# Post-norm sum of squares: the last feature block moves from the Vector engine's running sum to a second accumulating TensorE column sum

A Trainium2 kernel in raw Bass, reviewed for correctness before it was run.

## The reference

~~~python
import math
import jax, jax.numpy as jnp
from jax import lax
import numpy as np
D_MODEL = 1024
BATCH = 1
SEQ = 512
DEPTH = 1
HEAD_DIM = 64
Q_BLOCK = 128
NSA_Q_HEADS = 8
NSA_KV_GROUPS = 2
NSA_HPG = NSA_Q_HEADS // NSA_KV_GROUPS
CMP_BLOCK = 32
CMP_STRIDE = 16
CMP_HIDDEN = 4 * HEAD_DIM
SLC_BLOCK = 64
N_SELECT = 16
N_LOCAL_FORCED = 2
WIN = 512
DIL_PATTERNS = ((128, 1), (512, 4), (2048, 16))
DIL_HPG = 4
DIL_HEADS = DIL_HPG * len(DIL_PATTERNS)
REL_BUCKETS = 32
REL_MAX_DIST = 2048
N_HEADS_TOTAL = NSA_Q_HEADS + DIL_HEADS
D_FF = 2816
EPS = 1e-6
NEG = -1e30
BIG = 1e30
NSA_Q_W = NSA_Q_HEADS * HEAD_DIM
NSA_KV_W = NSA_KV_GROUPS * HEAD_DIM
DIL_W = DIL_HEADS * HEAD_DIM
PROJ_WIDTHS = (NSA_Q_W, NSA_KV_W, NSA_KV_W, NSA_KV_W, NSA_KV_W, NSA_KV_W, NSA_KV_W,
               3 * NSA_Q_HEADS, DIL_W, DIL_W, DIL_W, D_MODEL, D_MODEL)
PROJ_WIDTH = sum(PROJ_WIDTHS)
BRANCH_A_W = NSA_Q_W
BRANCH_B_W = DIL_HPG * HEAD_DIM
kernel_name = "hybrid_nsa_dilated_macaron_block"
def rms_norm(x, g):
    xf = x.astype(jnp.float32)
    y = xf * lax.rsqrt(jnp.mean(xf * xf, axis=-1, keepdims=True) + EPS)
    return (y * g.astype(jnp.float32)).astype(x.dtype)
def swiglu(x, w_gu, w_down):
    g, u = jnp.split(x @ w_gu, 2, axis=-1)
    return (jax.nn.silu(g) * u) @ w_down
def t5_bucket(dist):
    max_exact = REL_BUCKETS // 2
    d = jnp.maximum(dist, 0)
    df = jnp.maximum(d, max_exact).astype(jnp.float32)
    large = max_exact + (jnp.log(df / max_exact) / math.log(REL_MAX_DIST / max_exact)
                         * (REL_BUCKETS - max_exact)).astype(jnp.int32)
    large = jnp.minimum(large, REL_BUCKETS - 1)
    return jnp.where(d < max_exact, d, large)
def masked_softmax(s, mask):
    s = jnp.where(mask, s, NEG)
    m = jnp.max(s, axis=-1, keepdims=True)
    p = jnp.where(mask, jnp.exp(s - m), 0.0)
    den = jnp.sum(p, axis=-1, keepdims=True)
    probs = p / jnp.maximum(den, 1e-30)
    lse = m[..., 0] + jnp.log(jnp.maximum(den[..., 0], 1e-30))
    return probs, lse
def nsa_attention(q, k_cmp, v_cmp, k_slc, v_slc, k_win, v_win, gates,
                  pos_k, w1_k, w2_k, pos_v, w1_v, w2_v, rel_tab):
    B_, S_, H, dh = q.shape
    G, hpg = NSA_KV_GROUPS, NSA_HPG
    scale = dh ** -0.5
    dtype = q.dtype
    n_cmp = (S_ - CMP_BLOCK) // CMP_STRIDE + 1
    blk_idx = np.arange(n_cmp)[:, None] * CMP_STRIDE + np.arange(CMP_BLOCK)[None, :]
    cmp_end = jnp.asarray(blk_idx[:, -1], jnp.int32)
    def compress(a, pos, w1, w2):
        blocks = a[:, blk_idx] + pos[None, None, :, None, :]
        blocks = blocks.transpose(0, 1, 3, 2, 4).reshape(B_, n_cmp, G, CMP_BLOCK * dh)
        return (jax.nn.silu(blocks @ w1) @ w2).transpose(0, 2, 1, 3)
    kc = compress(k_cmp, pos_k, w1_k, w2_k)
    vc = compress(v_cmp, pos_v, w1_v, w2_v)
    n_slc = S_ // SLC_BLOCK
    n_sel = min(N_SELECT, n_slc)
    slc_start = np.arange(n_slc) * SLC_BLOCK
    overlap = (blk_idx[:, :1] < slc_start[None] + SLC_BLOCK) & (blk_idx[:, -1:] >= slc_start[None])
    cmp_to_slc = jnp.asarray(overlap, jnp.float32)
    slc_ids = jnp.arange(n_slc, dtype=jnp.int32)
    qg = q.reshape(B_, S_, G, hpg, dh).transpose(0, 2, 3, 1, 4)
    gg = gates.reshape(B_, S_, G, hpg, 3).transpose(0, 2, 3, 1, 4)
    ks = k_slc.transpose(0, 2, 1, 3)
    vs = v_slc.transpose(0, 2, 1, 3)
    kw = jnp.pad(k_win.transpose(0, 2, 1, 3), ((0, 0), (0, 0), (WIN, 0), (0, 0)))
    vw = jnp.pad(v_win.transpose(0, 2, 1, 3), ((0, 0), (0, 0), (WIN, 0), (0, 0)))
    tab = rel_tab.reshape(REL_BUCKETS, G, hpg)
    tab_g = tab.transpose(1, 0, 2)
    g_ids = jnp.arange(G)[None, :, None, None]
    gather_rows = jax.vmap(jax.vmap(lambda a, i: a[i]))
    n_wk = WIN + Q_BLOCK
    dist_w = np.arange(Q_BLOCK)[:, None] + WIN - np.arange(n_wk)[None, :]
    band_w = jnp.asarray((dist_w >= 0) & (dist_w < WIN))
    bias_w = tab[t5_bucket(jnp.asarray(dist_w, jnp.int32))].transpose(2, 3, 0, 1)
    def chunk(c):
        t0 = c * Q_BLOCK
        t = t0 + jnp.arange(Q_BLOCK, dtype=jnp.int32)
        qc = lax.dynamic_slice_in_dim(qg, t0, Q_BLOCK, axis=3)
        gc = lax.dynamic_slice_in_dim(gg, t0, Q_BLOCK, axis=3)
        dist_c = t[:, None] - cmp_end[None, :]
        s_c = jnp.einsum('bghqd,bgkd->bghqk', qc, kc, preferred_element_type=jnp.float32) * scale
        s_c = s_c + tab[t5_bucket(dist_c)].transpose(2, 3, 0, 1)
        p_c, _ = masked_softmax(s_c, dist_c >= 0)
        o_c = jnp.einsum('bghqk,bgkd->bghqd', p_c.astype(dtype), vc)
        imp = jnp.einsum('bghqk,ks->bgqs', p_c, cmp_to_slc)
        rel = (t // SLC_BLOCK)[:, None] - slc_ids[None, :]
        forced = (slc_ids[None, :] == 0) | ((rel >= 0) & (rel < N_LOCAL_FORCED))
        score = jnp.where(forced, BIG, jnp.where(rel < 0, NEG, imp))
        _, sel = lax.top_k(score, n_sel)
        pos = (sel[..., None] * SLC_BLOCK + jnp.arange(SLC_BLOCK, dtype=jnp.int32))
        pos = pos.reshape(B_, G, Q_BLOCK, n_sel * SLC_BLOCK)
        pos_flat = pos.reshape(B_, G, Q_BLOCK * n_sel * SLC_BLOCK)
        k_sel = gather_rows(ks, pos_flat).reshape(B_, G, Q_BLOCK, n_sel * SLC_BLOCK, dh)
        v_sel = gather_rows(vs, pos_flat).reshape(B_, G, Q_BLOCK, n_sel * SLC_BLOCK, dh)
        dist_s = t[:, None] - pos
        bias_s = jnp.moveaxis(tab_g[g_ids, t5_bucket(dist_s)], -1, 2)
        s_s = jnp.einsum('bghqd,bgqkd->bghqk', qc, k_sel, preferred_element_type=jnp.float32) * scale + bias_s
        p_s, _ = masked_softmax(s_s, (dist_s >= 0)[:, :, None])
        o_s = jnp.einsum('bghqk,bgqkd->bghqd', p_s.astype(dtype), v_sel)
        kwc = lax.dynamic_slice_in_dim(kw, t0, n_wk, axis=2)
        vwc = lax.dynamic_slice_in_dim(vw, t0, n_wk, axis=2)
        kpos = t0 - WIN + jnp.arange(n_wk, dtype=jnp.int32)
        s_w = jnp.einsum('bghqd,bgkd->bghqk', qc, kwc, preferred_element_type=jnp.float32) * scale + bias_w
        p_w, _ = masked_softmax(s_w, band_w & (kpos >= 0)[None, :])
        o_w = jnp.einsum('bghqk,bgkd->bghqd', p_w.astype(dtype), vwc)
        return gc[..., 0:1] * o_c + gc[..., 1:2] * o_s + gc[..., 2:3] * o_w
    out = lax.map(chunk, jnp.arange(S_ // Q_BLOCK, dtype=jnp.int32))
    return out.transpose(1, 0, 4, 2, 3, 5).reshape(B_, S_, H * dh)
def strided_band_attention(q, k, v, rel_tab, steps, dilation):
    B_, S_, h, dh = q.shape
    L = S_ // dilation
    n_blk = -(-L // Q_BLOCK)
    Lp = n_blk * Q_BLOCK
    N = B_ * dilation
    def blocks(a):
        a = a.reshape(B_, L, dilation, h, dh).transpose(0, 2, 1, 3, 4).reshape(N, L, h, dh)
        a = jnp.pad(a, ((0, 0), (0, Lp - L), (0, 0), (0, 0)))
        return a.reshape(N, n_blk, Q_BLOCK, h, dh)
    def with_prev(a):
        prev = jnp.pad(a[:, :-1], ((0, 0), (1, 0), (0, 0), (0, 0), (0, 0)))
        return jnp.concatenate([prev, a], axis=2)
    qb = blocks(q)
    kk = with_prev(blocks(k))
    vv = with_prev(blocks(v))
    qi = np.arange(Q_BLOCK)[:, None]
    kj = np.arange(2 * Q_BLOCK)[None, :]
    dist = qi + Q_BLOCK - kj
    mask = ((dist >= 0) & (dist <= steps))[None] & \
        ((np.arange(n_blk)[:, None, None] > 0) | (kj[None] >= Q_BLOCK))
    bias = rel_tab[t5_bucket(jnp.asarray(dist * dilation, jnp.int32))].transpose(2, 0, 1)
    s = jnp.einsum('nbqhd,nbkhd->nbhqk', qb, kk, preferred_element_type=jnp.float32) * dh ** -0.5 + bias
    p, lse = masked_softmax(s, jnp.asarray(mask)[None, :, None])
    o = jnp.einsum('nbhqk,nbkhd->nbqhd', p.astype(v.dtype), vv).reshape(N, Lp, h, dh)[:, :L]
    lse = lse.transpose(0, 1, 3, 2).reshape(N, Lp, h)[:, :L]
    def unstride(a):
        return a.reshape((B_, dilation, L) + a.shape[2:]).swapaxes(1, 2).reshape((B_, S_) + a.shape[2:])
    return unstride(o), unstride(lse)
def dilated_attention(q, k, v, rel_tab):
    B_, S_, _, dh = q.shape
    outs, lses = [], []
    for g, (window, dilation) in enumerate(DIL_PATTERNS):
        hs = slice(g * DIL_HPG, (g + 1) * DIL_HPG)
        o, lse = strided_band_attention(q[:, :, hs], k[:, :, hs], v[:, :, hs], rel_tab[:, hs],
                                        window // dilation, dilation)
        outs.append(o)
        lses.append(lse)
    w = jax.nn.softmax(jnp.stack(lses), axis=0)
    o = jnp.sum(w[..., None] * jnp.stack(outs).astype(jnp.float32), axis=0).astype(q.dtype)
    return o.reshape(B_, S_, DIL_HPG * dh)
def setup_inputs(seed: int = 0) -> dict:
    key = jax.random.key(seed)
    ks = jax.random.split(key, 24)
    def w(k, shape, fan_in):
        return jax.random.normal(k, shape, jnp.float32) * fan_in ** -0.5
    def gain(k):
        return 1.0 + 0.05 * jax.random.normal(k, (DEPTH, D_MODEL), jnp.float32)
    L = DEPTH
    return {
        "x": jax.random.normal(ks[0], (BATCH, SEQ, D_MODEL), jnp.float32),
        "ffn1_norm_pre": gain(ks[1]),
        "ffn1_w_gu": w(ks[2], (L, D_MODEL, 2 * D_FF), D_MODEL),
        "ffn1_w_down": w(ks[3], (L, D_FF, D_MODEL), D_FF),
        "ffn1_norm_post": gain(ks[4]),
        "mix_norm_pre": gain(ks[5]),
        "w_in": w(ks[6], (L, D_MODEL, PROJ_WIDTH), D_MODEL),
        "cmp_pos_k": 0.1 * jax.random.normal(ks[7], (L, CMP_BLOCK, HEAD_DIM), jnp.float32),
        "cmp_w1_k": w(ks[8], (L, CMP_BLOCK * HEAD_DIM, CMP_HIDDEN), CMP_BLOCK * HEAD_DIM),
        "cmp_w2_k": w(ks[9], (L, CMP_HIDDEN, HEAD_DIM), CMP_HIDDEN),
        "cmp_pos_v": 0.1 * jax.random.normal(ks[10], (L, CMP_BLOCK, HEAD_DIM), jnp.float32),
        "cmp_w1_v": w(ks[11], (L, CMP_BLOCK * HEAD_DIM, CMP_HIDDEN), CMP_BLOCK * HEAD_DIM),
        "cmp_w2_v": w(ks[12], (L, CMP_HIDDEN, HEAD_DIM), CMP_HIDDEN),
        "w_branch_nsa": w(ks[13], (L, BRANCH_A_W, D_MODEL), BRANCH_A_W),
        "w_branch_dil": w(ks[14], (L, BRANCH_B_W, D_MODEL), BRANCH_B_W),
        "w_out": w(ks[15], (L, D_MODEL, D_MODEL), D_MODEL),
        "mix_norm_post": gain(ks[16]),
        "ffn2_norm_pre": gain(ks[17]),
        "ffn2_w_gu": w(ks[18], (L, D_MODEL, 2 * D_FF), D_MODEL),
        "ffn2_w_down": w(ks[19], (L, D_FF, D_MODEL), D_FF),
        "ffn2_norm_post": gain(ks[20]),
        "rel_bias": 0.1 * jax.random.normal(ks[21], (REL_BUCKETS, N_HEADS_TOTAL), jnp.float32),
    }
def reference(x, ffn1_norm_pre, ffn1_w_gu, ffn1_w_down, ffn1_norm_post, mix_norm_pre, w_in,
              cmp_pos_k, cmp_w1_k, cmp_w2_k, cmp_pos_v, cmp_w1_v, cmp_w2_v,
              w_branch_nsa, w_branch_dil, w_out, mix_norm_post,
              ffn2_norm_pre, ffn2_w_gu, ffn2_w_down, ffn2_norm_post, rel_bias):
    B_, S_, _ = x.shape
    split_idx = [int(i) for i in np.cumsum(PROJ_WIDTHS)[:-1]]
    def heads(a, n):
        return a.reshape(B_, S_, n, HEAD_DIM)
    for l in range(DEPTH):
        x = x + 0.5 * rms_norm(swiglu(rms_norm(x, ffn1_norm_pre[l]), ffn1_w_gu[l], ffn1_w_down[l]),
                               ffn1_norm_post[l])
        h = rms_norm(x, mix_norm_pre[l])
        (q_n, kc, vc, ksl, vsl, kwn, vwn, g_n, q_d, k_d, v_d, g_a, g_b) = jnp.split(h @ w_in[l], split_idx, axis=-1)
        y_nsa = nsa_attention(heads(q_n, NSA_Q_HEADS), heads(kc, NSA_KV_GROUPS), heads(vc, NSA_KV_GROUPS),
                              heads(ksl, NSA_KV_GROUPS), heads(vsl, NSA_KV_GROUPS),
                              heads(kwn, NSA_KV_GROUPS), heads(vwn, NSA_KV_GROUPS),
                              jax.nn.sigmoid(g_n).reshape(B_, S_, NSA_Q_HEADS, 3),
                              cmp_pos_k[l], cmp_w1_k[l], cmp_w2_k[l], cmp_pos_v[l], cmp_w1_v[l], cmp_w2_v[l],
                              rel_bias[:, :NSA_Q_HEADS])
        y_dil = dilated_attention(heads(q_d, DIL_HEADS), heads(k_d, DIL_HEADS), heads(v_d, DIL_HEADS),
                                  rel_bias[:, NSA_Q_HEADS:])
        merged = jax.nn.sigmoid(g_a) * (y_nsa @ w_branch_nsa[l]) + jax.nn.sigmoid(g_b) * (y_dil @ w_branch_dil[l])
        x = x + rms_norm(merged @ w_out[l], mix_norm_post[l])
        x = x + 0.5 * rms_norm(swiglu(rms_norm(x, ffn2_norm_pre[l]), ffn2_w_gu[l], ffn2_w_down[l]),
                               ffn2_norm_post[l])
    return x
_drawn_inputs = setup_inputs
def setup_inputs(seed=0):
    import zlib
    import numpy as np
    out = dict(_drawn_inputs(seed))
    spreads = {}
    factors = {'cmp_pos_k': 5.941, 'ffn2_norm_post': 3.745}
    for name, (base, spread) in spreads.items():
        noise = np.random.default_rng([zlib.crc32(name.encode()), seed]).standard_normal(out[name].shape)
        drawn = base * np.exp(spread * noise) if base else spread * noise
        out[name] = __import__('jax').numpy.asarray(drawn.astype(out[name].dtype))
    for name, factor in factors.items():
        out[name] = (out[name] * factor).astype(out[name].dtype)
    return out
~~~

## The kernel before

This version passed the check below.

Parts that the change does not touch are left out, as marked.

~~~python
import math
import concourse.bass as bass
import numpy as np
from concourse import mybir
F32 = mybir.dt.float32
F32R = mybir.dt.float32r
ALU = mybir.AluOpType
ACT = mybir.ActivationFunctionType
AX_X = mybir.AxisListType.X
P = 128
S, D, F = 512, 1024, 2816
NT = S // P
KD = D // P
KF = F // P
HD = 64
NSA_H, NSA_G, HPG = 8, 2, 4
DIL_H, SLOTS = 12, 4
CB, CS = 32, 16
NCMP = (S - CB) // CS + 1
CPAD = 32
BUCKETS, MAX_DIST = 32, 2048
EPS = 1e-6
SCALE = HD ** -0.5
MASKED = 1e30
BIGGEST = 3e38
QN = 0
KCMP, VCMP, KSLC, VSLC, KWIN, VWIN = (NSA_H * HD + i * NSA_G * HD for i in range(6))
GN = NSA_H * HD + 6 * NSA_G * HD
QD = GN + 3 * NSA_H
KDL = QD + DIL_H * HD
VDL = KDL + DIL_H * HD
GA = VDL + DIL_H * HD
GB = GA + D
DIL_KEYS = 2 * P
NSA_W = 640
CMP_W = 1024
D0_W = 384
D12_W = 256
NSA_AT, CMP_AT = 0, NSA_W
# ... lines 40 to 42 left out
TAB_W = D2_AT + D12_W
assert TAB_W == 5 * S
BIAS_PARTS = ((0, 1), (2, 3, 4))
BIAS_BANKS = (4, 5, 6, 4, 5)
CMP_ZERO = CB - 1 + CS * (CPAD - 1)
W = 2048
UP, DOWN = KF, KF // 2
FFN1 = 0
PROJ = FFN1 + UP + DOWN
NPROJ, NV, NCOMP = 10, 4, 4
MIX = PROJ + NPROJ
GATE = MIX + NV + NCOMP
NGATE = 8
BDIL = GATE + NGATE
BNSA = BDIL + 1
OUT = BNSA + 2
FFN2 = OUT + 4
STEPS = FFN2 + UP + DOWN
PAIR_PROJ = UP
PAIR_GATE = PAIR_PROJ + NV
# ... lines 63 to 106 left out
def layer_kernel(nc, x, g1_pre, w1_gu, w1_down, g1_post, gm_pre, w_in, pos_k, cw1_k, cw2_k,
                 pos_v, cw1_v, cw2_v, w_bn, w_bd, w_out, gm_post, g2_pre, w2_gu, w2_down, g2_post,
                 rel, onehot, out):
    DIL, CMP, NSA = units()
    NDU, NNU = len(DIL), len(NSA)
    N0 = NDU + NT
    K = 1024
    ARENA = 207 * K
    base = (nc.sbuf_base + 31) // 32 * 32
    nc.alloc_sbuf_tensor("arena", [P, ARENA], mybir.dt.uint8)
# ... lines 117 to 124 left out
    R = 96 * K
    Y = R + 88 * K
    SM = Y + 16 * K
# ... lines 128 to 195 left out
    sq = small("sq", [S])
    acc = small("acc", [S])
    rb = at("rb", SM, [S])
    hid_k = at("hid_k", R + 88 * K, [2, 64])
# ... lines 200 to 217 left out
    ps = nc.alloc_psum_tensor("ps", [P, 8, S], F32)
    vec_dram = nc.dram_tensor("bias_by_distance", [20, TAB_W], F32, kind="Internal").ap()
    rep_n = nc.dram_tensor("bias_rows_sparse", [P, NSA_H, NSA_W], F32, kind="Internal").ap()
    rep_d0 = nc.dram_tensor("bias_rows_dense", [P, SLOTS, D0_W], F32, kind="Internal").ap()
    rep_d1 = nc.dram_tensor("bias_rows_strided4", [P, SLOTS, D12_W], F32, kind="Internal").ap()
    rep_d2 = nc.dram_tensor("bias_rows_strided16", [P, SLOTS, D12_W], F32, kind="Internal").ap()
    rep_c = nc.dram_tensor("bias_rows_compressed", [CPAD, NSA_H, CMP_W], F32, kind="Internal").ap()
    st_dram = nc.dram_tensor("dilated_stats", [S, 16], F32, kind="Internal").ap()
    c_dram = nc.dram_tensor("dilated_weights", [S, 8], F32, kind="Internal").ap()
    sem = lambda name: nc.alloc_semaphore(name)
# ... lines 228 to 238 left out
    h_ready, hhi_ready, hlo_ready = sem("h_ready"), sem("hhi_ready"), sem("hlo_ready")
    y_done, y_squared, y_summed = sem("y_done"), sem("y_squared"), sem("y_summed")
    ss_done, sd_ready, rstd_ready, rb_ready = sem("ss_done"), sem("sd_ready"), sem("rstd_ready"), sem("rb_ready")
    x_scaled, x_new, x_new_pool, x_squared = sem("x_scaled"), sem("x_new"), sem("x_new_pool"), sem("x_squared")
    xhi_ready, xlo_ready, gates_scaled, gn_scaled, rstd_s_done = (
# ... lines 244 to 271 left out
    MODES = ((0, 0), (0, 1), (1, 0))
# ... lines 273 to 300 left out
    FIN = (((0, 4, 0), (1, 5, 0), (2, 6, 0)), ((3, 4, 1), (4, 5, 2)), ((5, 4, 4), (6, 5, 5), (7, 6, 5)))
    def xlo_event(r, m):
        return xlo_ready, KD * r + m + 1
    def x_event(r, m):
        if r in (1, 2):
            return x_new_pool, KD * (r - 1) + m + 1
        return x_new, m + 1
    def square_of(p, m):
        return acc if m == 0 else sq if m % 2 else sq_mix if p == 1 else sq_ffn
    def b_event(m):
        return (b_done, m + 1) if m < KD - 1 else (w_used, BDIL + 1)
    def a_event(m):
        return (a_done, m + 1 - m // 4) if m % 4 < 3 else (w_used, BNSA + m // 4 + 1)
    ALL = DIL + CMP + NSA
    NU = len(ALL)
    block = nc.Block()
    with block:
# ... lines 318 to 385 left out
        def _(pool):
# ... lines 387 to 397 left out
            def add_y(r):
                for m in range(KD):
                    pool.wait_ge(x_scaled, KD * (r - 1) + m + 1)
                    pool.tensor_tensor(xres[:, m, :], xres[:, m, :], ysb[:, m, :], ALU.add).then_inc(x_new_pool, 1)
            def sum_squares(r):
                for m in range(1, KD):
                    pool.wait_ge(x_squared, KD * (r - 1) + m + 1)
                    if m > 1:
                        pool.wait_ge(x_summed, (KD - 1) * (r - 1) + m - 1)
                    pool.tensor_tensor(acc[:, :], x_sq[:, 0, :] if m == 1 else acc[:, :], x_sq[:, m, :],
                                       ALU.add).then_inc(x_summed, 1)
            pool.wait_ge(vec_copied, 5)
# ... lines 410 to 421 left out
            add_y(1)
            sum_squares(1)
            pool.wait_ge(w_used, PROJ)
            pool.dma_start(wg_raw[:, :, :], by_k(w_in[:, GN:GN + 24])).then_inc(wg_loaded, 16)
# ... lines 426 to 460 left out
                    pool.tensor_tensor(o_dil[:, g, r, :, :], o_dil[:, g, r, :, :],
                                       c.unsqueeze(2).broadcast_to([P, SLOTS, HD]), ALU.mult).then_inc(odil_scaled, 1)
            add_y(2)
            sum_squares(2)
        @block.scalar
        def _(act):
            def hi(i, c, paired=False):
                act.wait_ge(raw_loaded[c % 2], 32 * i + 32 * (c // 2 + 1))
                if not (isinstance(i, int) and 2 * i + c < 2):
                    act.wait_ge(w_used, 2 * i + (c - 1))
                for dst, src in paired_views(ring_hi, c) if paired else [(ring_hi[:, c % 2, :], ring_raw[:, c % 2, :])]:
                    e = act.activation(dst, src, ACT.Copy)
                e.then_inc(hi_ready, 1)
            def hi_halves(n):
                act.wait_ge(raw_loaded[n % 2], 32 * (n // 2 + 1))
                act.wait_ge(w_used, n - 1)
                for half, done in ((slice(0, W // 2), hi_half), (slice(W // 2, W), hi_ready)):
                    act.activation(ring_hi[:, n % 2, half], ring_raw[:, n % 2, half], ACT.Copy).then_inc(done, 1)
            def root(i):
                act.wait_ge(ss_done, i)
                act.activation(sd[:, :], ps[:, 7 if i == 5 else 4 if i % 2 else 6, 0:S:P], ACT.Sqrt, scale=1.0 / D,
                               bias=eps[:, :]).then_inc(sd_ready, 1)
            def warm_root():
                act.wait_ge(consts, 6)
                act.activation(warm[:, :], eps[:, :], ACT.Sqrt, scale=1.0 / D, bias=eps[:, :])
            def round_x(r, g, chunks=range(KD)):
                for m in chunks:
                    act.wait_ge(*x_event(r, m))
                    act.activation(xn_hi[:, m, :], xres[:, m, :], ACT.Copy, scale=gains[:, g, m:m + 1]).then_inc(xhi_ready, 1)
                    if r:
                        act.activation(x_sq[:, m, :], xres[:, m, :], ACT.Square).then_inc(x_squared, 1)
            def take_y(p, m):
                if m == 0:
                    warm_root()
                act.wait_ge(*y_event(p, m))
                if m >= 3:
                    act.wait_ge(y_summed, 7 * p + m - 2)
                act.activation(square_of(p, m)[:, :], ps[:, m, :], ACT.Square).then_inc(y_squared, 1)
                if p == 2:
                    act.activation(y_gained[:, m, :], ps[:, m, :], ACT.Copy, scale=gains[:, 5, m:m + 1]).then_inc(y_copied, 1)
                else:
                    act.activation(ysb[:, m, :], ps[:, m, :], ACT.Copy)
            def copy_x(part):
                for j, bank, copies in FIN[part]:
                    act.wait_ge(xfT_done, j + 1)
                    act.activation(x_fin[j // NT][:, j % NT, :], ps[:, bank, :], ACT.Copy).then_inc(xf_copied, 1)
            def ffn(base, pair0, h0, p):
                def up(i, u):
                    act.wait_ge(g_scaled, 2 * i + (h0 + u + 1))
                    act.activation(silu_g[:, u, :], silu_g[:, u, :], ACT.Silu).then_inc(act_read, 1)
                    if p == 2 and isinstance(i, int) and u == 1:
                        copy_x(2)
                    if not (isinstance(i, int) and 2 * i + u == 0):
                        hi(i, base + u + 2)
                    act.wait_ge(h_ready, 2 * i + (h0 + u + 1))
                    act.activation(hT_hi[:, bass.ds(i * (2 * S) + u * S, S)], h_f32[:, u, :], ACT.Copy).then_inc(hhi_ready, 1)
                if p:
                    copy_x(0)
                hi(0, base + 2)
                if p:
                    copy_x(1)
                    root(4)
                for u in range(2):
                    up(0, u)
                    for c in BIAS_PARTS[u] if p == 0 else ():
                        act.wait_ge(vec_mm, c + 1)
                        act.activation(bias_vec[0:20, c * S:c * S + S], ps[0:20, BIAS_BANKS[c], :], ACT.Copy,
                                       scale=-1.0).then_inc(vec_copied, 1)
                with act.Fori(1, UP // 2) as i:
                    for u in range(2):
                        up(i, u)
                n = base + UP + 2
                hi(0, n)
# ... lines 534 to 536 left out
                if p == 0:
                    hi(0, PROJ, paired=True)
                for m in range(KD):
                    take_y(p, m)
# ... lines 541 to 558 left out
            ffn(FFN1, 0, 0, 0)
            hi(0, PROJ + 1, paired=True)
            round_x(1, 2)
            hi(0, PROJ + 2)
# ... lines 563 to 647 left out
            root(3)
            hi(0, FFN2 + 1)
            round_x(2, 4)
            ffn(FFN2, PAIR_FFN2, UP, 2)
        @block.vector
        def _(dve):
            chained = [0]
            def chain(instruction):
                chained[0] += 1
                instruction.then_inc(dve_chain, 1)
                dve.wait_ge(dve_chain, chained[0])
            def lo(i, c, paired=False):
                dve.wait_ge(hi_ready, 2 * i + (c + 1))
                whole = [(ring_lo[:, c % 2, :], ring_raw[:, c % 2, :])]
                rounded = [ring_hi[:, c % 2, :]]
                if paired:
                    whole, rounded = paired_views(ring_lo, c), [dst for dst, _ in paired_views(ring_hi, c)]
                for (dst, src), r in zip(whole, rounded):
                    e = dve.tensor_tensor(dst, src, f32(r), ALU.subtract)
                e.then_inc(lo_ready, 1)
            def lo_halves(n, count):
                for half, ready, at in ((slice(0, W // 2), hi_half, count), (slice(W // 2, W), hi_ready, n + 1)):
                    dve.wait_ge(ready, at)
                    e = dve.tensor_tensor(ring_lo[:, n % 2, half], ring_raw[:, n % 2, half], f32(ring_hi[:, n % 2, half]), ALU.subtract)
                e.then_inc(lo_ready, 1)
            def invert(i):
                dve.wait_ge(sd_ready, i + 1)
                dve.reciprocal(rstd[:, :], sd[:, :]).then_inc(rstd_ready, 1)
                dve.wait_ge(rb_ready, i + 1)
            def lo_x(r, g, m):
                dve.wait_ge(xhi_ready, KD * r + m + 1)
                dve.scalar_tensor_tensor(out=xn_lo[:, m, :], in0=xres[:, m, :], scalar=gains[:, g, m:m + 1],
                                         in1=f32(xn_hi[:, m, :]), op0=ALU.mult, op1=ALU.subtract).then_inc(xlo_ready, 1)
            def sum_y(p, m):
                dve.wait_ge(y_squared, KD * p + m + 1)
                if m >= 2:
                    dve.wait_ge(y_summed, 7 * p + m - 1)
                dve.tensor_tensor(acc[:, :], acc[:, :], square_of(p, m)[:, :], ALU.add).then_inc(y_summed, 1)
            def add_y(p, g, then):
                invert(2 * p + 1)
                for m in range(KD + 1):
                    if m < KD:
                        dve.scalar_tensor_tensor(out=ysb[:, m, :], in0=ysb[:, m, :], scalar=gains[:, g, m:m + 1],
                                                 in1=ps[:, 5, :], op0=ALU.mult, op1=ALU.mult).then_inc(x_scaled, 1)
                    if m >= 2:
                        then(m - 2)
                then(KD - 1)
            def ffn(base, pair0, h0, p, g):
                def up(i, u):
                    first = isinstance(i, int) and 2 * i + u < 2
                    slot = (base + u) % 2
                    dve.wait_ge(w_used, 2 * i + (base + u + 1))
                    if not first:
                        dve.wait_ge(h_ready, 2 * i + (h0 + u - 1))
                        dve.wait_ge(hhi_ready, 2 * i + (h0 + u - 1))
                        dve.wait_ge(hlo_ready, 2 * i + (h0 + u - 1))
                    dve.tensor_tensor(silu_g[:, u, :], ps[:, 2 * slot, :], rb[:, :], ALU.mult).then_inc(g_scaled, 1)
                    dve.tensor_tensor(h_f32[:, u, :], ps[:, 2 * slot + 1, :], rb[:, :], ALU.mult).then_inc(up_scaled, 1)
                    dve.wait_ge(act_read, 2 * i + (pair0 + u + 1))
                    dve.wait_ge(up_scaled, 2 * i + (h0 + u + 1))
                    dve.tensor_tensor(h_f32[:, u, :], silu_g[:, u, :], h_f32[:, u, :], ALU.mult).then_inc(h_ready, 1)
                    if not (first and u == 0):
                        lo(i, base + u + 2)
                    dve.wait_ge(hhi_ready, 2 * i + (h0 + u + 1))
                    at_j = bass.ds(i * (2 * S) + u * S, S)
                    dve.tensor_tensor(hT_lo[:, at_j], h_f32[:, u, :], f32(hT_hi[:, at_j]),
                                      ALU.subtract).then_inc(hlo_ready, 1)
                lo(0, base + 1)
                lo(0, base + 2)
                if p:
                    invert(4)
                else:
                    dve.wait_ge(rb_ready, 1)
                chain(dve.tensor_copy(rb[:, :], ps[:, 7, :]))
                for u in range(2):
                    up(0, u)
                if p == 0:
                    dve.wait_ge(vec_stored, 16)
                with dve.Fori(1, UP // 2) as i:
                    for u in range(2):
                        up(i, u)
                n = base + UP + 2
                lo(0, n)
                with dve.Fori(0, (DOWN - 3) // 2) as i:
                    for u in range(1, 3):
                        lo(i, n + u)
                if p == 0:
                    lo(0, PROJ, paired=True)
                for m in range(1, KD):
                    sum_y(p, m)
                if p == 0:
                    add_y(p, g, lambda m: lo_x(1, 2, m))
            dve.memset(tab[BUCKETS:BUCKETS + 1, :], -MASKED).then_inc(tab_ready, 1)
            dve.wait_ge(cT_gains, 1)
            dve.tensor_copy(gains[:, 0, :], ps[:, 5, 0:KD]).then_inc(gains_ready, 1)
            dve.wait_ge(gains_ready, 1)
            for m in range(KD):
                dve.wait_ge(xT_done, m + 1)
                dve.tensor_copy(xres[:, m, :], ps[:, m % 4, :]).then_inc(x_new, 1)
                if m >= 3:
                    lo_x(0, 0, m - 3)
                if m == 5:
                    lo(0, 0)
            for m in range(KD - 3, KD):
                lo_x(0, 0, m)
            dve.wait_ge(sd_ready, 1)
            dve.reciprocal(rstd[:, :], sd[:, :]).then_inc(rstd_ready, 1)
            dve.wait_ge(cT_gains, 2)
            chain(dve.tensor_copy(gains[:, 1:6, :].rearrange("p a b -> p (a b)"), ps[:, 6, KD:6 * KD]))
            dve.tensor_copy(posT[:, :, :].rearrange("p a b -> p (a b)"), ps[:, 6, 6 * KD:80])
            for g in (1, 5):
                e = dve.tensor_scalar(gains[:, g, :], gains[:, g, :], 0.5, None, ALU.mult)
            chain(e)
            ffn(FFN1, 0, 0, 0, 1)
            lo(0, PROJ + 1, paired=True)
            lo(0, PROJ + 2)
            dve.wait_ge(*xlo_event(1, KD - 1))
            chain(dve.memset(vc_diag[:, :, :], 0.0))
            chain(dve.memset(kc_pad[:, :, :], 0.0))
            invert(2)
            chain(dve.tensor_copy(rb[:, :], ps[:, 7, :]))
            def take(dst, n, scale, strided):
                for c in range(2):
                    to, of, by = dst[:, c, :], ps[:, 2 * (n % 2) + c, :], rb[:, :]
                    if strided:
# ... lines 773 to 791 left out
            for i in range(NPROJ):
                n = PROJ + i
                dve.wait_ge(w_used, n + 1)
                if i < 2:
                    take(qn[:, 2 * i:2 * i + 2, :], n, -SCALE, False)
                elif i < 4:
                    take(kv4[:, 2 * (i - 2):2 * (i - 2) + 2, :], n, 1.0, False)
                elif i < 7:
                    take(qd[:, 2 * (i - 4):2 * (i - 4) + 2, :], n, -SCALE, i > 4)
# ... lines 801 to 980 left out
                            else:
                                dve.wait_ge(yd_summed, 3 * c + g)
                                dst = yd[:, c, :].rearrange("p (l r) -> p r l", r=4)
                                dve.tensor_tensor(dst, src.rearrange("p (r l) -> p r l", r=4), dst,
                                                  ALU.add).then_inc(yd_summed, 1)
                    lo(0, GATE + i + 2)
                if i == 4:
                    for c in range(2):
                        dve.wait_ge(ydhi_ready, c + 1)
                        dve.tensor_tensor(yd_lo[:, c, :], yd[:, c, :], f32(yd_hi[:, c, :]), ALU.subtract).then_inc(ydlo_ready, 1)
                if i == 6:
                    for c in range(4):
                        dve.wait_ge(ynhi_ready, c + 1)
                        dve.tensor_tensor(yn_lo[:, c, :], ps[:, 4 + c, :], f32(yn_hi[:, c, :]), ALU.subtract).then_inc(ynlo_ready, 1)
            for m in range(KD):
                if m == 4:
                    lo(0, BDIL + 1)
                dve.wait_ge(act_read, PAIR_GATE + 4 + m // 2 + 1)
                dve.wait_ge(*b_event(m))
                dve.tensor_tensor(sig[:, KD + m, :], sig[:, KD + m, :], ps[:, 4 + m % 4, :], ALU.mult).then_inc(b_gated, 1)
            lo(0, BDIL + 2)
            for m in range(KD):
                dve.wait_ge(*a_event(m))
                if m == 0:
                    dve.wait_ge(b_gated, KD)
                dve.tensor_tensor(mrg[:, m % 2, 0, :], sig[:, m, :], ps[:, m % 4, :], ALU.mult).then_inc(a_gated, 1)
                dve.wait_ge(a_gated, m + 1)
                dve.tensor_tensor(mrg[:, m % 2, 1, :], mrg[:, m % 2, 0, :], sig[:, KD + m, :], ALU.add).then_inc(merged, 1)
                for done in ([m - 1] if m else []) + ([m] if m == KD - 1 else []):
                    dve.wait_ge(mhi_ready, done + 1)
                    dve.tensor_tensor(xn_lo[:, done, :], mrg[:, done % 2, 1, :], f32(xn_hi[:, done, :]),
                                      ALU.subtract).then_inc(mlo_ready, 1)
                if m % 4 == 3:
                    lo(0, BNSA + m // 4 + 2)
            for i in range(4):
                for m in (2 * i, 2 * i + 1):
                    if m:
                        sum_y(1, m)
                if i < 3:
                    lo(0, OUT + i + 2)
            add_y(1, 3, lambda m: lo_x(2, 4, m))
            ffn(FFN2, PAIR_FFN2, UP, 2, 5)
            dve.wait_ge(sd_ready, 6)
            chain(dve.reciprocal(rstd[:, :], sd[:, :]))
            for j in range(2 * NT):
                half, t = j // NT, j % NT
                dve.wait_ge(oT_done, j + 1)
                dve.scalar_tensor_tensor(out=o_tok[:, t, half * S:half * S + S], in0=ps[:, j, :], scalar=rstd[:, t:t + 1],
                                         in1=x_fin[half][:, t, :], op0=ALU.mult, op1=ALU.add).then_inc(o_ready, 1)
        @block.tensor
        def _(pe):
            def part(kind, slot, k0, width):
                return ring[kind][:, slot, k0:k0 + width]
            def cols_step(slot, norm=None, between={}):
                for k in range(KD):
                    if k in between:
                        between[k]()
                    if norm is not None:
                        pe.wait_ge(*xlo_event(norm, k))
                    for c in range(2):
                        for i, (a, b) in enumerate(MODES):
                            e = pe.matmul(ps[:, 2 * slot + c, :], part(a, slot, k * 256 + c * P, P), xn[b][:, k, :],
                                          start=(k == 0 and i == 0), stop=(k == KD - 1 and i == 2))
                e.then_inc(w_used, 1)
            def keep_warm(n, bank):
                for _ in range(n):
                    pe.matmul(ps[:, bank, 0:P], ident[:, :], ident[:, :], start=True, stop=True)
            def column_sums(bank, src, first, last):
                for t in range(NT):
                    e = pe.matmul(ps[:, bank, t * P:t * P + P], src[:, t * P:t * P + P], ones[:, :],
                                  start=(first and t == 0), stop=last, skip_group_check=True)
                return e
            def spread_rstd(i, bank, warm):
                keep_warm(warm, 6 if i == 0 else 3)
                pe.wait_ge(rstd_ready, i + 1)
                for t in range(NT):
                    e = pe.matmul(ps[:, bank, t * P:t * P + P], rstd[:, t:t + 1].broadcast_to([P, P]), ident[:, :],
                                  start=True, stop=True)
                e.then_inc(rb_ready, 1)
            def transpose_gains():
                pe.wait_ge(gains_loaded, 112)
                pe.transpose(ps[:, 6, 0:80], gains_row[0:80, :], ident[0:80, 0:80]).then_inc(cT_gains, 1)
            def x_by_token(part):
                for j, bank, copies in FIN[part]:
                    if copies:
                        pe.wait_ge(xf_copied, copies)
                    for c in range(4):
                        e = pe.transpose(ps[:, bank, c * P:c * P + P],
                                         xres[:, j // NT * 4 + c, j % NT * P:j % NT * P + P], ident[:, :])
                    e.then_inc(xfT_done, 1)
            def sum_x(r):
                pe.wait_ge(x_summed, (KD - 1) * r)
                if r == 2:
                    pe.wait_ge(xf_copied, 3)
                column_sums(6, acc[:, :], True, True).then_inc(ss_done, 1)
            def norm_y(p):
                pe.wait_ge(y_summed, 7 * p + 7)
                column_sums(4, acc[:, :], True, True).then_inc(ss_done, 1)
                spread_rstd(2 * p + 1, 5, 3)
                keep_warm(8, 3)
            def ffn(base, pair0, h0, p, norm):
                def up(i, u):
                    pe.wait_ge(lo_ready, 2 * i + (base + u + 1))
                    if not (isinstance(i, int) and 2 * i + u < 2):
                        pe.wait_ge(up_scaled, 2 * i + (h0 + u - 1))
                    first = isinstance(i, int) and i == 0
                    cols_step((base + u) % 2, norm if first and u == 0 else None,
                              {3: lambda: x_by_token(1), 4: lambda: sum_x(2), 6: lambda: spread_rstd(4, 7, 0)} if first and u == 1 and p else
                              {4: transpose_gains, 7: lambda: spread_rstd(0, 7, 0)} if first and u == 0 and not p else {})
                def down(i, u, order=range(KD), start=False, stop=False):
                    n0 = base + UP + u
                    pe.wait_ge(lo_ready, 2 * i + (n0 + 1))
                    for m in order:
                        if start and m == 0:
                            pe.wait_ge(up_scaled, h0 + UP)
                        for kk in range(2):
                            at_k = bass.ds(i * (4 * S) + (2 * u + kk) * S, S)
                            for q, (a, b) in enumerate(MODES):
                                e = pe.matmul(ps[:, m, :], part(a, n0 % 2, kk * D + m * P, P), hT[b][:, at_k],
                                              start=(start and kk == 0 and q == 0), stop=(stop and kk == 1 and q == 2),
                                              skip_group_check=True)
                        if stop and m < KD - 1:
                            e.then_inc(y_done, 1)
                    e.then_inc(w_used, 1)
                for u in range(2):
                    up(0, u)
                    if p == 2:
                        x_by_token(2 * u)
                    if p == 0:
                        pe.wait_ge(small_loaded, 32)
                        pe.wait_ge(tab_ready, 1)
                        for c in BIAS_PARTS[u]:
                            if c >= 3:
                                pe.wait_ge(vec_copied, c - 2)
                            pe.matmul(ps[0:20, BIAS_BANKS[c], :], tab[0:BUCKETS + 1, :], onehot_sb[0:BUCKETS + 1, c * S:c * S + S],
                                      start=True, stop=True).then_inc(vec_mm, 1)
                with pe.Fori(1, UP // 2) as i:
                    for u in range(2):
# ... lines 1119 to 1122 left out
                else:
                    pe.wait_ge(xf_copied, 2 * NT)
                down(0, 0, order=(4, 5, 6, 7, 0, 1, 2, 3), start=True)
                with pe.Fori(0, (DOWN - 3) // 2) as i:
                    for u in range(1, 3):
                        down(i, u)
                down(0, DOWN - 2)
                pe.wait_ge(hlo_ready, h0 + UP)
                down(0, DOWN - 1, stop=True)
                if p == 0:
                    norm_y(p)
# ... lines 1134 to 1159 left out
            def compress(i):
# ... lines 1161 to 1166 left out
                for l in range(8):
                    for q, (a, b) in enumerate(MODES):
                        e = pe.matmul(ps[0:64, 4 + kv, 0:256], blocks[b][:, 8 * (i % 2) + l, :], part(a, n % 2, l * 256, 256),
                                      start=(i % 2 == 0 and l == 0 and q == 0), stop=(i % 2 == 1 and l == 7 and q == 2),
                                      skip_group_check=True)
                e.then_inc(w_used, 1)
            for r in range(4):
                e = pe.matmul(ps[:, 6, r:r + 1], rb[0:1, r:S:4], ones[0:1, 0:1], start=True, stop=True)
            e.then_inc(rstd_s_done, 1)
            for i in range(NV):
# ... lines 1177 to 1235 left out
            def scores(u):
                if u >= 3:
                    pe.wait_ge(s_biased, u - 2)
                if NDU <= u < N0:
# ... lines 1240 to 1242 left out
                    for g in range(NSA_G):
                        pe.matmul(by_group[:, g], bias_cT[:, g, tokens], ident[:, :], start=(g == 0), stop=False,
                                  skip_group_check=True)
                    for h in range(HPG):
                        e = pe.matmul(ps[:, u % 3, 64 * h:64 * h + P], qn[:, h, tokens],
                                      kc_pad[:, :, :].rearrange("p g n -> p (g n)"), start=False, stop=True, skip_group_check=True)
                    e.then_inc(s_done, 1)
                    return
                c0 = 0
                for row in ALL[u]:
                    q, k, _ = operands(row)
                    c1 = c0 + P * len(row[3])
                    e = pe.matmul(ps[:, u % 3, c0:c1], q, k, start=True, stop=True)
                    c0 = c1
                e.then_inc(s_done, 1)
# ... lines 1258 to 1265 left out
            def values(u):
                pe.wait_ge(pT_ready, u + 1)
                if NDU <= u < N0:
# ... lines 1269 to 1273 left out
                    for g in range(NSA_G):
                        e = pe.matmul(ps[:, 7 - t % 2, g * 256:g * 256 + 256], pT_sb[:, u % 2, g * P:g * P + P],
                                      vc_diag[:, g, :], start=True, stop=True)
                    e.then_inc(pv_done, 1)
                    return
                x = 0
                for i, row in enumerate(ALL[u]):
                    _, _, v = operands(row)
                    if u < NDU:
                        bank, o0 = 5 + u % 2, i * HD
                    else:
                        bank, o0 = 5 + (u - N0) // 5 % 2, place(row) * HD
                    before, after = widen(row)
                    for j, vj in enumerate(v):
                        e = pe.matmul(ps[:, bank, o0 - before:o0 + HD + after], pT_sb[:, u % 2, x * P:x * P + P], vj,
                                      start=(j == 0), stop=(j == len(v) - 1))
                        x += 1
# ... lines 1291 to 1358 left out
            for m in range(KD):
                n = BNSA + m // 4
                if m % 4 == 0:
                    pe.wait_ge(lo_ready, n + 1)
                if m >= 4:
                    pe.wait_ge(a_gated, m - 3)
                for k in range(4):
                    for q, (a, b) in enumerate(MODES):
                        e = pe.matmul(ps[:, m % 4, :], part(a, n % 2, k * S + (m % 4) * P, P), ynp[b][:, k, :],
                                      start=(k == 0 and q == 0), stop=(k == 3 and q == 2))
                e.then_inc(a_done if m % 4 < 3 else w_used, 1)
            pe.wait_ge(b_gated, KD)
            for i in range(4):
                n = OUT + i
                pe.wait_ge(lo_ready, n + 1)
                if i < 2:
                    pe.wait_ge(a_gated, 4 + 2 * i + 2)
                order = [(k, c) for k in range(KD) for c in range(2)] if i == 0 else [(k, c) for c in range(2) for k in range(KD)]
                for k, c in order:
                    if i == 0 and c == 0:
                        pe.wait_ge(mlo_ready, k + 1)
                    for q, (a, b) in enumerate(MODES):
                        e = pe.matmul(ps[:, 2 * i + c, :], part(a, n % 2, k * 256 + c * P, P), xn[b][:, k, :],
                                      start=(k == 0 and q == 0), stop=(k == KD - 1 and q == 2))
                    if k == KD - 1:
                        e.then_inc(w_used if c else y_done, 1)
            norm_y(1)
            ffn(FFN2, PAIR_FFN2, UP, 2, 2)
            def y_by_token(j):
                for c in range(4):
                    e = pe.transpose(ps[:, j, c * P:c * P + P], y_gained[:, j // NT * 4 + c, j % NT * P:j % NT * P + P], ident[:, :])
                e.then_inc(oT_done, 1)
            pe.wait_ge(y_copied, 4)
            for j in range(NT):
                y_by_token(j)
            pe.wait_ge(y_copied, KD)
            pe.wait_ge(y_summed, 7 * 3)
            column_sums(7, acc[:, :], True, True).then_inc(ss_done, 1)
            for j in range(NT, 2 * NT - 1):
                y_by_token(j)
            pe.wait_ge(sd_ready, 6)
            y_by_token(2 * NT - 1)
INPUTS = ["x", "ffn1_norm_pre", "ffn1_w_gu", "ffn1_w_down", "ffn1_norm_post", "mix_norm_pre", "w_in",
          "cmp_pos_k", "cmp_w1_k", "cmp_w2_k", "cmp_pos_v", "cmp_w1_v", "cmp_w2_v",
          "w_branch_nsa", "w_branch_dil", "w_out", "mix_norm_post",
          "ffn2_norm_pre", "ffn2_w_gu", "ffn2_w_down", "ffn2_norm_post", "rel_bias"]
def kernel(**inputs):
    import concourse.bacc as bacc
    from concourse.bass_utils import run_bass_kernel_spmd
    nc = bacc.Bacc("TRN2", target_bir_lowering=False, num_devices=1)
    arrays, args = {}, []
    for name in INPUTS:
        a = np.ascontiguousarray(inputs[name])
        if name != "rel_bias":
            a = a[0]
        arrays[f"in_{name}"] = a
    arrays["bucket_of_distance"] = bucket_table()
    for name, a in arrays.items():
        args.append(nc.dram_tensor(name, a.shape, mybir.dt.from_np(a.dtype), kind="ExternalInput").ap())
    args.append(nc.dram_tensor("out", (S, D), F32, kind="ExternalOutput").ap())
    layer_kernel(nc, *args)
    r = run_bass_kernel_spmd(nc, [arrays], core_ids=[0])
    return r.results[0]["out"].reshape(1, S, D)
~~~

## The change

Each of the three post-norms needs the per-token sum of squares over eight feature blocks. Until now the Vector engine folded all eight into `acc` before TensorE reduced it across partitions, so the last add sat on the critical path. The change stops the running sum after block 6. TensorE reduces `acc` as soon as it is ready, then accumulates the block 7 square from `square_of(p, KD - 1)` into the same PSUM bank, which removes one Vector add and its semaphore hop per norm.

~~~diff
--- before.py
+++ after.py
@@ -493,9 +493,9 @@
                 if m == 0:
                     warm_root()
                 act.wait_ge(*y_event(p, m))
                 if m >= 3:
-                    act.wait_ge(y_summed, 7 * p + m - 2)
+                    act.wait_ge(y_summed, (KD - 2) * p + m - 2)
                 act.activation(square_of(p, m)[:, :], ps[:, m, :], ACT.Square).then_inc(y_squared, 1)
                 if p == 2:
                     act.activation(y_gained[:, m, :], ps[:, m, :], ACT.Copy, scale=gains[:, 5, m:m + 1]).then_inc(y_copied, 1)
                 else:
@@ -680,9 +680,9 @@
                                          in1=f32(xn_hi[:, m, :]), op0=ALU.mult, op1=ALU.subtract).then_inc(xlo_ready, 1)
             def sum_y(p, m):
                 dve.wait_ge(y_squared, KD * p + m + 1)
                 if m >= 2:
-                    dve.wait_ge(y_summed, 7 * p + m - 1)
+                    dve.wait_ge(y_summed, (KD - 2) * p + m - 1)
                 dve.tensor_tensor(acc[:, :], acc[:, :], square_of(p, m)[:, :], ALU.add).then_inc(y_summed, 1)
             def add_y(p, g, then):
                 invert(2 * p + 1)
                 for m in range(KD + 1):
@@ -732,9 +732,9 @@
                     for u in range(1, 3):
                         lo(i, n + u)
                 if p == 0:
                     lo(0, PROJ, paired=True)
-                for m in range(1, KD):
+                for m in range(1, KD - 1):
                     sum_y(p, m)
                 if p == 0:
                     add_y(p, g, lambda m: lo_x(1, 2, m))
             dve.memset(tab[BUCKETS:BUCKETS + 1, :], -MASKED).then_inc(tab_ready, 1)
@@ -1013,9 +1013,9 @@
                 if m % 4 == 3:
                     lo(0, BNSA + m // 4 + 2)
             for i in range(4):
                 for m in (2 * i, 2 * i + 1):
-                    if m:
+                    if 0 < m < KD - 1:
                         sum_y(1, m)
                 if i < 3:
                     lo(0, OUT + i + 2)
             add_y(1, 3, lambda m: lo_x(2, 4, m))
@@ -1072,11 +1072,15 @@
                 pe.wait_ge(x_summed, (KD - 1) * r)
                 if r == 2:
                     pe.wait_ge(xf_copied, 3)
                 column_sums(6, acc[:, :], True, True).then_inc(ss_done, 1)
+            def sum_squares(p, bank):
+                pe.wait_ge(y_summed, (KD - 2) * (p + 1))
+                column_sums(bank, acc[:, :], True, False)
+                pe.wait_ge(y_squared, KD * (p + 1))
+                column_sums(bank, square_of(p, KD - 1)[:, :], False, True).then_inc(ss_done, 1)
             def norm_y(p):
-                pe.wait_ge(y_summed, 7 * p + 7)
-                column_sums(4, acc[:, :], True, True).then_inc(ss_done, 1)
+                sum_squares(p, 4)
                 spread_rstd(2 * p + 1, 5, 3)
                 keep_warm(8, 3)
             def ffn(base, pair0, h0, p, norm):
                 def up(i, u):
@@ -1391,10 +1395,9 @@
             pe.wait_ge(y_copied, 4)
             for j in range(NT):
                 y_by_token(j)
             pe.wait_ge(y_copied, KD)
-            pe.wait_ge(y_summed, 7 * 3)
-            column_sums(7, acc[:, :], True, True).then_inc(ss_done, 1)
+            sum_squares(2, 7)
             for j in range(NT, 2 * NT - 1):
                 y_by_token(j)
             pe.wait_ge(sd_ready, 6)
             y_by_token(2 * NT - 1)
~~~

## The check

The check is the build for the chip, then a run in the instruction-level simulator with its race detector on. The run must end, and the outputs must be finite and agree with the reference within bounds. The ways it can end:

A. it passes
B. a data race: two accesses to the same memory (SBUF, PSUM or DRAM) that nothing orders, a PSUM bank conflict among them
C. a semaphore race: a wait that different increments can meet, or an increment or clear that is not ordered with a wait and can change what the wait sees
D. deadlock or hang: instructions wait on each other for ever, whether the build finds the cycle, the simulator stops, or the run times out
E. NaN or inf turns up in an output or on the way
F. wrong values: finite, but they differ from the reference by more than the check allows
G. a read of memory that was never written or still holds another tile's data, or an access out of bounds
H. the build refuses the kernel: no space, an operand or instruction that the hardware rules do not allow, or a check of the builder such as low-precision accumulation
I. the chip stops the program with an error

## The review, before the run

**Counts on `y_summed`.** `sum_y` now runs for m = 1..6 in `ffn` (`range(1, KD - 1)`) and in the OUT loop (`if 0 < m < KD - 1`). That is 6 increments per phase, with totals 6, 12 and 18.
- `sum_y(p, m)` waits for 6p + m - 1, which is its predecessor in the phase.
- `take_y` waits for 6p + m - 2. At m = 7 this is 6p + 5, so the add that read block 5 out of `sq` is finished before `sq` is overwritten. At m = 6 it is 6p + 4, which frees the even buffer.
- TensorE waits for `(KD - 2) * (p + 1)` = 6, 12, 18. All visible uses of the old factor 7 on `y_summed` are converted. The remaining `(KD - 1) * r` belongs to `x_summed`, whose Pool loop is unchanged.

**Counts on `y_squared`.** ScalarE adds 8 per phase, so `KD * (p + 1)` is met exactly by the Square of block 7. Only ScalarE increments it in the code shown, in program order.

**`sq`, newly read by TensorE.** `square_of(p, 7)` is `sq` for every p. Its writer is ordered by the `y_squared` wait. Its bytes are next written by the Vector engine's copy into `rb`, which lies over them and is written after `invert`; the next Square into `sq` is `take_y(p + 1, 1)`. That follows `y_event`, raised by later TensorE matmuls, and `root`, which waits for the `ss_done` now attached to the last matmul reading `sq`. It is allocated with `small`, like `acc`.

**`acc`.** The last Vector write is the add of block 6, covered by the `y_summed` wait. Later writers include Pool's `sum_squares(r)` and the next `take_y(…, 0)`. Both come after the chain `ss_done`, `sd_ready`, `rstd_ready`, `rb_ready`.

**PSUM bank 4, p = 0 and 1.** This is the place that deserves the least trust, because TensorE now starts before ScalarE has finished block 7. The add of block 6 waits for `y_squared` 8p + 7, the Square of block 6. In ScalarE order that comes after both the Square and the Copy of bank 4. ScalarE may still be reading banks 6 and 7, while TensorE writes only bank 4. The bank 3 warm-up matmuls and bank 5 spread come later, and the block 3 and block 5 reads are already finished.

**PSUM bank 7, p = 2.** `pe.wait_ge(y_copied, KD)` still precedes the sums, so both reads of block 7 are done. `y_by_token(7)` still waits for `sd_ready` 6.

**Accumulation flags.** The first call gives start only at t = 0. As the Trainium skill's PSUM page says, that clears the written bits of the whole bank, so t = 1..3 overwrite and set their bits. The second call has `first=False`, so all four column ranges accumulate. No other matmul enters the bank between the two calls. The old code already relied on the single start, and `skip_group_check=True` is kept.

**Result and layout.** `acc` holds blocks 0..6 and `sq` holds block 7, so every block is counted once. Both have shape [128, 512] from the same helper and pair with the same `ones`. `root` reads the same banks: 4, 4, 7. Only the order of fp32 additions changes.

**Progress.** TensorE's wait for block 7's square depends on the final matmul of the phase, already issued, and on Vector adds up to block 5. Neither depends on `norm_y`. After block 6 the Vector engine goes to `invert` or the `sd_ready` wait, fed by `root`. There is no cycle.

**`ysb`.** The Copy of block 7 has no increment, but `root` follows it on ScalarE and `add_y` starts from `sd_ready`. This does not need the removed add.

**Names.** Pool's `sum_squares` is local to another function, so the TensorE helper does not shadow it.

**Residual risk.** An omitted section could wait on `y_summed` with the old count, or place another buffer over `sq`. Nothing visible suggests the first; `rb` does lie over `sq`, and after the norms of phases 0 and 1 the Vector engine copies into it behind `invert`.

Chances: A 0.90, B 0.03, C 0.01, D 0.025, E 0.005, F 0.02, G 0.005, H 0.005, I 0.00.

Forecast: A.

## The result

The version passed the check.

## Which parts matter

Each of these was run through the same check:

- the change without its part at lines 497 to 497 (from `act.wait_ge(y_summed, 7 * p + m - 2)`) of the kernel before: deadlocked ("DeadlockException: Deadlock detected! / simulate(): machine quiescent with 39 timeline(s) still parked — deadlock: /   core 0 I-1413: parked on SemWait { wait: SyncWait { sync_type: semaphore, id: 135, ant_name: Some("y_summed"), wait_mode: sem_ge_imm, wait_value: Some(15), wait_reg: None }, receive_overhead_ns: 8 }")
- the change without its part at lines 684 to 684 (from `dve.wait_ge(y_summed, 7 * p + m - 1)`) of the kernel before: deadlocked ("DeadlockException: Deadlock detected! / simulate(): machine quiescent with 52 timeline(s) still parked — deadlock: /   core 0 I-1247: parked on SemWait { wait: SyncWait { sync_type: semaphore, id: 135, ant_name: Some("y_summed"), wait_mode: sem_ge_imm, wait_value: Some(8), wait_reg: None }, receive_overhead_ns: 8 }")

## Why

**The factor on `y_summed`.** The change lowers the number of Vector adds per phase from seven to six. Each phase's waits must therefore count from 6p. Two runs put one old line back and left the rest changed, and both deadlocked.

With the old ScalarE wait `7 * p + m - 2`, phase 0 is unaffected because p is 0. In phase 1 the wait is m + 5. The Vector engine can supply 6 from phase 0 plus the adds of blocks 1 to m - 1, which is also m + 5, so the phase gets through with nothing to spare.

In phase 2 at m = 3 the wait is 15. The two earlier phases give 12, and the adds of blocks 1 and 2 bring it to 14. The next add, `sum_y(2, 3)`, first needs `y_squared` from the Square of block 3. That Square stands behind the parked wait in ScalarE's own code. The reported value is 15, so the slip survived one phase before it showed.

With the old Vector wait `7 * p + m - 1`, phase 1 at m = 2 asks for 8. Phase 0 gave 6 and `sum_y(1, 1)` makes 7. The eighth increment belongs to the add directly behind this wait, so the Vector engine waits for itself.

The tool reports the value 8. `take_y(1, 4)` in its changed form also waits for 8, so the value alone does not say which engine the printed line belongs to. The shortage at 7 explains either.

**The reads of `acc` and `sq`.** TensorE takes `acc` after `pe.wait_ge(y_summed, (KD - 2) * (p + 1))`, which is 6, 12 and 18: the add of block 6 in each phase. It takes `sq` after `pe.wait_ge(y_squared, KD * (p + 1))`, the Square of block 7. A count one lower on the first wait, or on the second in phases 0 and 1, would admit an unordered read (not run).

ScalarE may overwrite `sq` with block 7 only after count 6p + 5, when block 5 has been added. Afterwards `ss_done` sits on the last matmul of the second sum, and the later writers of `acc` and `sq` follow from it. `ss_done` still rises once per norm, so the index in `root` stays right.

**Bank 4 in phases 0 and 1.** The Copy of block 4 carries no increment in these phases. The add of block 6 waits for the Square of block 6, which ScalarE issues after that Copy. TensorE's first write therefore comes later, while ScalarE may still be reading banks 6 and 7. In phase 2 bank 7 is guarded by `pe.wait_ge(y_copied, KD)`. That already implies the Square of block 7, so the second wait inside the helper adds nothing there.

**Accumulation.** Only t = 0 of the first call starts the group. The second call passes `first=False`, so it adds to all four column ranges. With `first=True` there, the t = 0 matmul would clear the bank's written bits and the sum over `acc` would be lost (not run).

**What stays open.** The parts that shorten the two Vector loops, and the TensorE parts, were not removed one at a time. No timing is shown, so the gain in speed is not established.

## On a chip

The Trainium skill's PSUM page says that two engines accessing one bank and quadrant at the same time raise an error, while different banks run clean. A chip run would therefore test whether ScalarE's Copy of bank 4, which has no increment of its own and is covered through later Squares, has finished before TensorE writes there. No chip run is shown.

## The review in hindsight

The forecast was right. The step that the two runs bear on was the count on `y_summed`: "That is 6 increments per phase, with totals 6, 12 and 18", followed by checking each wait against it and noting that "All visible uses of the old factor 7 on `y_summed` are converted". The two runs confirm that this was a place where a missed line is fatal.

The review named bank 4 as the place that deserves the least trust and closed it through the Square of block 6. The runs with a part left out do not touch that point, but the full version passed with the race detector on.

It stopped short of working out what one unconverted wait would do. The numbers were at hand: 14 available against 15 wanted on ScalarE in phase 2, and 7 against 8 on the Vector engine in phase 1.

## What to carry to other kernels

When a change alters how often a semaphore rises per phase, find every wait whose value is built from that number and recount each one, over all phases. Do not stop at the first phase: the multiplier vanishes at p = 0, and one old wait here was met exactly in phase 1 and fell one short in phase 2. For an accumulation split into two calls over the same quadrants of one bank, check that only the first matmul of the first call starts the group and that it writes all of those quadrants, since the PSUM page says a start clears the written bits of the whole bank on the quadrants it writes.
